# Two-layer modulated network: MLA and differential attention, gated-state mixer, gated FFN

A Trainium2 kernel in Tile, and a series of changes to it. Each change is traced through the code, then its result is given.

The kernel runs two layers over 640 tokens in five tiles of 128, with fp32 matrices split into `hi` and `lo` parts so that three TensorE products stand for one. Weights stream through `wload` into `raw` tiles or reused regions, `wprep` splits them into `hi` and `lo` tiles, and `take` and `done` keep a bounded number live. The FFN in `ffn7` forms each unit from seven products over six stored forms plus one derived form, and accumulates its groups into a DRAM copy of the residual until the final group reads it back into `x`. `ada_gen` is a background generator that computes most of the modulation vectors piece by piece between other work. Tile orders the engines by tracked reads and writes, tile slots are granted per tag in code order, and `load` chains weight loads on the SP queue.

## The inputs

The reference program's inputs, by name, type and shape:

~~~text
x_prompt: float32 [1, 128, 1024]
x_sample: float32 [1, 512, 1024]
cache_mla_ckv: float32 [1, 1, 128, 128]
cache_mla_krope: float32 [1, 1, 128, 32]
cache_diff_k: float32 [1, 1, 4, 128, 128]
cache_diff_v: float32 [1, 1, 4, 128, 128]
state_mlstm_C: float32 [1, 1, 2, 8, 64, 128]
state_mlstm_n: float32 [1, 1, 2, 8, 64]
state_mlstm_m: float32 [1, 1, 2, 8]
c: float32 [1, 1024]
c_ctx: float32 [1024]
w_ada: float32 [2, 1024, 6144]
b_ada: float32 [2, 6144]
g_mix: float32 [2, 1024]
g_ffn: float32 [2, 1024]
w_ffn_in: float32 [2, 1024, 5632]
w_ffn_out: float32 [2, 2816, 1024]
w_in_ab: float32 [1, 1024, 1952]
g_q_lora: float32 [1, 256]
g_kv_lora: float32 [1, 128]
w_uq: float32 [1, 256, 768]
w_ukv: float32 [1, 128, 1024]
diff_lambda: float32 [1, 4, 64]
g_diff_subln: float32 [1, 128]
w_out_ab: float32 [1, 1024, 1024]
w_in_c: float32 [1, 1024, 3104]
b_gate_c: float32 [1, 32]
g_mlstm: float32 [1, 128]
w_out_c: float32 [1, 1024, 1024]
g_final: float32 [1024]
~~~

## The kernel

This version passes the check below. Parts that the changes do not touch are left out, as marked.

~~~python
import math
from contextlib import contextmanager
import numpy as np
import concourse.bass as bass
import concourse.tile as tile
from concourse import mybir
F32 = mybir.dt.float32
F32R = mybir.dt.float32r
BF16 = mybir.dt.bfloat16
AF = mybir.ActivationFunctionType
ALU = mybir.AluOpType
AX = mybir.AxisListType
PSUM = bass.MemoryType.PSUM
NT = 5
TOK = 640
EPS = 1e-6
LAM_INIT = 0.8 - 0.6 * math.exp(-0.3 * 0)
SCALE_A = 96.0 ** -0.5
SCALE_B = 64.0 ** -0.5
ACT_SET = "natural_log_exp_and_others"
ADA_IN = [0, 0, 0, 2, 2, 2, 2, 2, 1, 1, 1, 0, 0]
ADA_VO = [1, 0, 1, 1]
ADA_MLA = {1: 1, 2: 1, 3: 1, 4: 1, 5: 1, 6: 1, 9: 1, 11: 1, 13: 1, 14: 1, 16: 1, 19: 1, 21: 1, 24: 2, 26: 1, 28: 1, 29: 1, 31: 1, 33: 1, 34: 1, 36: 1, 38: 1}
PARTS = [8, 1, 3, 2, 5, 4, 7, 6]
BACK_MLA = {1: 0, 4: 2, 5: 5, 8: 1}
BACK_DIFF = {1: 0, 2: 0, 3: 1, 4: 2, 5: 3, 6: 3, 7: 4, 8: 1}
MAX_BACK = 5
KEY_STACKS = {2: [(0, 0), (0, 1), (1, 0)], 10: [(1, 1)], 11: [(2, 0)], 15: [(2, 1), (3, 0)], 17: [(3, 1)], 16: [(4, 0)], 26: [(4, 1)]}
MERGED_T = {(3, 3): [(2, 1), (4, 1)], (2, 2): [(1, 1)], (1, 3): [(0, 0), (0, 1)], (2, 0): [(1, 0)], (3, 2): [(2, 0), (3, 0), (4, 0)]}
ATT_END = [('begin', 0), ('begin', 2), ('begin', 1), ('step', 4), ('step', 1), ('begin', 3), ('step', 2), ('T', 3), ('step', 0), ('step', 3)]
HEAD_STEP = [('last', -2), ('state', -1), ('scores', 0), ('out0', -1), ('keys', 0), ('weights', 0), ('out1', -1), ('out3', -1), ('pair', 1), ('out2', -1), ('out4', -1), ('decay', 1)]
LOOP_OUT = {(7, 'scores'): [('begin', 0)], (6, 'out3'): [('T', 2)], (7, 'out1'): [('T', 3)], (8, 'out0'): [('T', 4)], (8, 'weights'): [('begin', 1)], (6, 'keys'): [('T', 0)], (6, 'out4'): [('T', 1)], (8, 'out2'): [('begin', 2)], (8, 'decay'): [('begin', 3)]}
OUT_ORDER = [4, 0, 2, 1, 3]
ADA_FFN = [(u, n) for u in (1, 2) for n in (1, 2, 4, 6)] + [(u, n) for u in range(3, 8) for n in (2, 4, 6)][:14]
GROUPS7 = [[(0, 6), (6, 10), (10, 16), (16, 22)], [(0, 6), (6, 12), (12, 18), (18, 22)]]
ORDER7 = [4, 0, 1, 2, 3]
def order7(l, d0, d1):
    us = range(d0 // 2, d1 // 2)
    steps = [(u, n) for u in us for n in range(7)]
    if l == 1 and d0 == 0:
        first = [(0, 0), (0, 1), (1, 0)]
        steps = first + [s for s in steps if s not in first]
    return steps
def build(tc, nc, A):
    from contextlib import ExitStack
    with ExitStack() as ctx:
        _build(ctx, tc, nc, A)
def _build(ctx, tc, nc, A):
    V, S, G, PE, SP = nc.vector, nc.scalar, nc.gpsimd, nc.tensor, nc.sync
    pool = lambda name, bufs, **kw: ctx.enter_context(tc.tile_pool(name=name, bufs=bufs, **kw))
    cp = pool("cp", 1)
    Lp = pool("Lp", 5)
    Wp = pool("Wp", 5)
    Tp = pool("Tp", 7)
    sp = pool("sp", 11)
# ... lines 56 to 58 left out
    xs_dram = dp.tile([TOK, 1024], F32, name="xs_dram", tag="xs")
    xa_dram = [dp.tile([TOK, 1024], F32, name=f"xa_dram{l}", tag=f"xa{l}") for l in range(2)]
    m_dram = dp.tile([64, TOK], F32, name="m_dram", tag="md")
    e_dram = dp.tile([64, 512], F32, name="e_dram", tag="ed")
    cnt = [0]
    def nm(s):
        cnt[0] += 1
        return f"{s}_{cnt[0]}"
    def L(name, dt=F32):
        return Lp.tile([128, 5160], dt, name=nm(name), tag="L")
    def T(cols, name="t", dt=F32):
        return Tp.tile([128, cols], dt, name=nm(name), tag="t")
    def ts(cols, name="ts", dt=F32):
        return sp.tile([128, cols], dt, name=nm(name), tag="ts", bufs=6)
    def sm(cols=1):
        return sp.tile([128, cols], F32, name=nm("s"), tag=f"s{cols}")
    def u1(name="u1"):
        return u1p.tile([128, 512], F32, name=nm(name), tag="u1")
    def u2(name="u2"):
        return u2p.tile([128, 2, 512], F32, name=nm(name), tag="u2")
    def gate_slot(name):
        return cp.tile([128, 2, 1024], F32, name=nm(name), tag="gate")
# ... lines 81 to 83 left out
    ones = cp.tile([128, 1], F32, name="ones")
    eps = cp.tile([128, 1], F32, name="eps")
    V.memset(eps, EPS)
    V.memset(ones, 1.0)
    lnb = cp.tile([128, 1], F32, name="lnb")
    V.memset(lnb, math.log(1.0 - LAM_INIT))
    cT = cp.tile([128, 2, 8], F32, name="cT")
    SP.dma_start(cT, A["cT"])
    ident = cp.tile([128, 128], F32, name="ident")
    SP.dma_start(ident, A["ident"])
    bT = cp.tile([128, 2, 6, 8], F32, name="bT")
    gT = cp.tile([128, 2, 2, 8], F32, name="gT")
    def sigmoid(out, src):
        S.activation(out, src, AF.Exp, scale=-1.0)
        S.activation(out, out, AF.Ln, bias=ones[0:out.shape[0]])
        S.activation(out, out, AF.Exp, scale=-1.0)
    cs = cp.tile([128, 2, 8], F32, name="cs")
# ... lines 101 to 104 left out
    cB = [cp.tile([128, 1024], F32, name=f"cB{c}", tag=f"cB{c}") for c in range(2)]
    vecs = [cp.tile([128, 6, 8, 2], F32, name=f"vecs{l}") for l in range(2)]
    neglam = cp.tile([128, 1], F32, name="neglam")
    def wspecs():
        def chunk(src, nkc):
            for u in range(nkc // 2):
                yield src[:, 2 * u:2 * u + 2, :]
# ... lines 112 to 119 left out
        for l in range(2):
            if l == 1:
                for i in range(8):
                    yield A["winqk"][i]
                for i in range(5):
                    yield from chunk(A[f"winvo{i}"], 8)
            for half in range(2):
                yield from chunk(A["w_oab" if l == 0 else "w_oc"][half], 8)
            for d0, d1 in GROUPS7[l]:
                st = {u: {"u": A["ffs"][l, u], "n": u, "l": l} for u in range(d0 // 2, d1 // 2)}
                for u, step in order7(l, d0, d1):
                    yield st[u], step
                for half in range(2):
                    yield from chunk(A["ffo"][l, half][:, d0:d1, :], d1 - d0)
    NW = [5]
    HELD = 5
    specs = wspecs()
    raws = []
    ready = []
    own7 = [None]
    live = [0]
    loads = []
    def load(raw, src):
        if loads:
            with tc.issue_after(loads[-1]):
                i = SP.dma_start(raw, src)
        else:
            i = SP.dma_start(raw, src)
        loads[:] = [i.ins]
    def wload():
        src = next(specs, None)
        if src is None:
            return False
        live[0] += 1
        if isinstance(src, tuple):
            st, step = src
            first, second = {0: ((0, 0), None), 1: ((0, 1), None), 2: ((1, 0), (1, 1)), 4: ((1, 0), (0, 0)), 6: ((1, 1), None)}.get(step, (None, None))
            if first:
                u = st["n"]
                if step > 1 or st["n"] + st["l"] == 0 or (st["l"], u, step) == (1, 1, 0):
                    raw = Wp.tile([128, 2, 4, 128], F32, name=nm("wr"), tag="raw", bufs=4)
                elif u == 0:
                    raw = cp.tile([128, 2, 4, 128], F32, name=nm("wr"), tag=f"cB{step}")
                else:
                    place = 2 * (u % 2) + step
                    if own7[0] is None:
                        own7[0] = L("own")
                    raw = own7[0][:, place * 1024:(place + 1) * 1024].rearrange("p (d k c) -> p d k c", d=2, c=128)
                st[step] = raw
                load(raw, st["u"][first])
                if second:
                    G.dma_start(raw, st["u"][second], accum_op=ALU.add)
            raws.append(src)
            return True
        raw = Wp.tile(list(src.shape), F32, name=nm("wr"), tag="raw", bufs=4)
        load(raw, src)
        raws.append(raw)
        return True
    def wprep(n=99):
        for _ in range(min(n, len(raws))):
            if n == 99 and live[0] - len(raws) >= HELD:
                break
            raw = src = raws.pop(0)
            if isinstance(raw, tuple):
                st, step = raw
                if step == 3:
                    V.tensor_tensor(out=st[0], in0=st[0], in1=st[2], op=ALU.add)
                    V.tensor_tensor(out=st[1], in0=st[1], in1=st[0], op=ALU.add)
                raw = st[{3: 0, 5: 1}.get(step, step)]
            hi = Wp.tile(list(raw.shape), F32R, name=nm("whi"), tag="hi")
            lo = Wp.tile(list(raw.shape), F32R, name=nm("wlo"), tag="lo")
            S.copy(hi, raw)
            (G if isinstance(src, tuple) and src[1] in (4,) else V).tensor_tensor(out=lo, in0=raw, in1=hi.bitcast(F32), op=ALU.subtract)
            ready.append((hi, lo))
    def wfill(limit=None):
        while live[0] < (limit or NW[0]) and wload():
            wprep()
    def take():
        if not ready:
            wprep(1)
        if not ready:
            wfill(live[0] + 1)
        return ready.pop(0)
    def done(n=1, prep=True):
        live[0] -= n
        if prep:
            wprep()
            wfill()
        else:
            while live[0] < NW[0] and wload():
                pass
    def ada_fin(l, j, ms):
        dst = vecs[l][:, j, ms, :]
        ln = ms.stop - ms.start
        V.tensor_tensor(out=dst, in0=dst, in1=bT[:, l, j, ms].unsqueeze(2).to_broadcast([128, ln, 2]), op=ALU.add)
        if j in (1, 4):
            g = gT[:, 0 if j == 1 else 1, l, ms].unsqueeze(2).to_broadcast([128, ln, 2])
            V.scalar_tensor_tensor(out=dst, in0=dst, scalar=1.0, in1=g, op0=ALU.add, op1=ALU.mult)
    def ada_dot(l, j, m, w, cs_=(0, 1)):
        for c in cs_:
            junk = T(1024, "junk", BF16)
            V.scalar_tensor_tensor(out=junk, in0=w, scalar=1.0, in1=cB[c], op0=ALU.mult, op1=ALU.mult,
                                   accum_out=vecs[l][:, j, m, c:c + 1])
    g_dram = {}
    pend = []
    def ada_gen():
        for l in range(2):
            for j in ((2, 3, 4, 5) if l == 0 else (0, 1, 2, 3, 4, 5)):
                for m in range(8):
                    raw = Wp.tile([128, 1024], F32, name=nm("araw"), tag="raw", bufs=4)
                    load(raw, A["w_adaT"][l, j, m])
                    ada_dot(l, j, m, raw, (0,))
                    yield
                    ada_dot(l, j, m, raw, (1,))
                    if m == 7:
                        ada_fin(l, j, slice(0, 8))
                    if m == 1 and pend:
                        pend.pop()()
                    yield
                def gates_out(l=l, j=j):
# ... lines 240 to 243 left out
                    gd = dp.tile([8, 2, 128], F32, name=nm("gd"), tag=nm("gd"))
# ... lines 245 to 249 left out
        yield
        pend.pop()()
    ada = ada_gen()
    adan = [0]
    def half_ada():
        next(ada, None)
        adan[0] += 0.5
    def bg_ada(n):
        for _ in range(2 * n):
            half_ada()
    def load_gate(l, j):
        while (l, j) not in g_dram:
            bg_ada(1)
        g = gate_slot("g")
        for c in range(2):
            src = g_dram[(l, j)][:, c, :].unsqueeze(0).to_broadcast([128, 8, 128])
            G.dma_start(g[:, c, :].rearrange("p (m d) -> p m d", d=128), src)
        return g
    def mm3(ps, sh, sl, mh, ml, first, last):
        PE.matmul(ps, sh, mh, start=first, stop=False)
        PE.matmul(ps, sh, ml, start=False, stop=False)
        PE.matmul(ps, sl, mh, start=False, stop=last)
    def nat(ps, hh, hl, t, ch, part=None, hook=None):
        n = 8 if part is not None else 2 * len(ch)
        sl = slice(t * 128, (t + 1) * 128)
        for u, (wh, wl) in enumerate(ch):
            if part is not None and part != u // 2:
                continue
            for k2 in range(2):
# ... lines 279 to 282 left out
    def trans_gemm(outs, wh, wl, hh, hl, nkc=8):
        for kc in range(nkc):
            for i, (w_, h_) in enumerate(((wh, hh), (wh, hl), (wl, hh))):
                for ps, sl in outs:
                    PE.matmul(ps, w_(kc), h_[:, kc, sl], start=(kc == 0 and i == 0), stop=(kc == nkc - 1 and i == 2))
    EVEN = [(0, 320), (320, 640)]
    SKEW = [(0, 384), (384, 640)]
    def outs_of(ps2, cuts):
        return [(ps2[:, i, 0:b - a], slice(a, b)) for i, (a, b) in enumerate(cuts)]
    def start_pair(us, wfs, hh, hl, norm_last):
        norm_last()
        for c, (a, b) in enumerate(SKEW):
            for p in range(2):
                trans_gemm([(us[c][:, p, 0:b - a], slice(a, b))], wfs[2 * p], wfs[2 * p + 1], hh, hl)
    def rstd_of(ssq, n, post=None):
        r = sm(ssq.shape[-1])
        S.activation(r, ssq, AF.Ln, bias=eps, scale=1.0 / n)
        S.activation(r, r, AF.Exp, scale=-0.5, **({} if post is None else {"bias": post}))
        return r
    split_ins = []
    @contextmanager
    def after_split():
        with tc.issue_after(split_ins[0]), tc.issue_after(split_ins[1]):
            yield
    def split_hT(f3, hh, hl, ks, t):
        tok = slice(t * 128, (t + 1) * 128)
        a = S.copy(hh[:, ks, tok], f3)
        b = V.tensor_tensor(out=hl[:, ks, tok], in0=f3, in1=hh[:, ks, tok].bitcast(F32), op=ALU.subtract)
        split_ins[:] = [a.ins, b.ins]
    def ssq0(x_ap):
        junk = T(512, "junk", BF16)
        q = sp.tile([128, 1], F32, name=nm("q"), tag="q", bufs=6)
        S.activation(junk, x_ap[:, 0:512], AF.Square, scale=1.0 / 32, accum_out=q)
        V.tensor_scalar_add(q, q, EPS)
        return q
# ... lines 318 to 324 left out
    def norm_a(x_ap, q):
        r = norm_r(x_ap, q)
        xn = []
        for half in range(2):
            b = T(512, "xn")
            src = x_ap[:, half * 512:(half + 1) * 512]
            if half == 0:
                V.tensor_scalar_mul(b, src, r)
            else:
                S.activation(b, src, AF.Copy, scale=r)
            xn.append(b)
        return xn
    def norm_f(xn, t, vec, which):
        c = 0 if t < 4 else 1
        for half in range(2):
            ps = u1("nt")
            for m in range(4):
                PE.transpose(ps[:, m * 128:(m + 1) * 128], xn[half][:, m * 128:(m + 1) * 128], ident)
            f = T(512, "f")
            for m in range(4):
                kc = half * 4 + m
                o_, i_ = f[:, m * 128:(m + 1) * 128], ps[:, m * 128:(m + 1) * 128]
                sc, sh = vec[:, which + 1, kc, c:c + 1], vec[:, which, kc, c:c + 1]
                if half == 0:
                    V.tensor_scalar(out=o_, in0=i_, scalar1=sc, scalar2=sh, op0=ALU.mult, op1=ALU.add)
                else:
                    S.activation(o_, i_, AF.Identity, bias=sh, scale=sc)
            yield f
    def norm_b(xn, t, vec, which, hh, hl):
        for half, f in enumerate(norm_f(xn, t, vec, which)):
            split_hT(f.rearrange("p (m t) -> p m t", t=128), hh, hl, slice(half * 4, half * 4 + 4), t)
    def hT_pair():
        a, b = L("hh", F32R), L("hl", F32R)
        v = lambda z: z[:, 0:5120].rearrange("p (k t) -> p k t", t=640)
        return v(a), v(b)
    class Halves:
        def __init__(self, s):
            self.s, self.tiles = s, {}
        def __getitem__(self, i):
            p, k, tok = i
            if isinstance(k, slice):
                return self.tiles[k.start // 4][:, self.s, :, tok]
            return self.tiles[k // 4][:, self.s, k % 4, tok]
    def mT_tile(src, t, hh, hl, halves=(0, 1)):
        for half in halves:
            ps = u1("mt")
            for m in range(4):
                PE.transpose(ps[:, m * 128:(m + 1) * 128], src[:, (half * 4 + m) * 128:(half * 4 + m + 1) * 128], ident)
            split_hT(ps.rearrange("p (m t) -> p m t", t=128), hh, hl, slice(half * 4, half * 4 + 4), t)
    def residual(ps, t, half, gate, x_old, x_new, c0=0, c1=512):
        cols = slice(half * 512 + c0, half * 512 + c1)
        tmp = T(c1 - c0, "tmp")
        V.tensor_tensor(out=tmp, in0=ps, in1=gate[:, 0 if t < 4 else 1, cols], op=ALU.mult)
        V.tensor_tensor(out=x_new[:, t, cols], in0=tmp, in1=x_old, op=ALU.add)
    def proj_step(ch, t, half, mh, ml, gate, xdram, x, ps=None, hook=None):
        xr = T(512, "xr")
        G.dma_start(xr, xdram[t * 128:(t + 1) * 128, half * 512:(half + 1) * 512])
        begun = ps is not None
        if not begun:
            ps = u1("op")
        nat(ps, mh, ml, t, ch, 1 if begun else None, hook)
        residual(ps, t, half, gate, xr, x)
    def take_n(n):
        return [take() for _ in range(n)]
    FORMS = ["f1", "f2", "t1", "t2", "t3", "f3", "t4"]
    class Forms:
        def __init__(self):
            big = [L("form", F32R) for _ in range(2)]
            r = [b[:, 1280 * i:1280 * (i + 1)] for b in big for i in range(4)]
            for tag, n in (("stp", 3096), ("ph", 2968)):
                z = cp.tile([128, n], F32R, name=nm("form"), tag=tag)
                r += [z[:, 0:1280], z[:, 1280:2560]]
            self.p = {f: tuple(self.view(r[2 * i + j]) for j in range(2)) for i, f in enumerate(FORMS[:6])}
            self.old = {}
        def view(self, z):
            return z.rearrange("p (k t) -> p k t", t=320)
        def split(self, name, f, cols, neg=False, eng=None):
            hi, lo = (z[:, :, cols] for z in self.p[name])
            if neg:
                S.activation(hi, f, AF.Copy, scale=-1.0)
                V.scalar_tensor_tensor(out=lo, in0=f, scalar=-1.0, in1=hi.bitcast(F32), op0=ALU.mult, op1=ALU.subtract)
            else:
                S.copy(hi, f)
                (eng or V).tensor_tensor(out=lo, in0=f, in1=hi.bitcast(F32), op=ALU.subtract)
        def tile(self, xn, t, vec, which):
            f = [z.rearrange("p (m t) -> p m t", t=128) for z in norm_f(xn, t, vec, which)]
            if t < 2:
                self.first(f, slice(t * 128, t * 128 + 128))
                self.old[t] = f[0]
            elif t < 4:
                self.second(self.old.pop(t - 2), f, slice(t * 128 - 256, t * 128 - 128))
            else:
                a, b = ([z[:, :, c:c + 64] for z in f] for c in (0, 64))
                self.first(a, slice(256, 320))
                self.second(a[0], b, slice(256, 320))
        def first(self, f, cols):
            for i in range(2):
                self.split(("f1", "f2")[i], f[i], cols, True)
        def second(self, f, g, cols):
            V.tensor_tensor(out=f, in0=g[0], in1=f, op=ALU.subtract)
            self.split("t1", f, cols)
            V.tensor_tensor(out=f, in0=g[1], in1=f, op=ALU.subtract)
            self.split("t2", f, cols)
            self.split("f3", g[1], cols, True)
            G.tensor_tensor(out=g[0], in0=g[0], in1=g[1], op=ALU.subtract)
            self.split("t3", g[0], cols, eng=G)
        def last(self, hi, lo):
            hi, lo = self.p["t4"] = self.view(hi), self.view(lo)
            for k in range(2):
                ks = slice(2 * k, 2 * k + 2)
                u = v2(T(640, "t4"))
                p = [z[:, ks].bitcast(F32) for n in ("f2", "t2") for z in self.p[n]]
                V.tensor_tensor(out=u, in0=p[0], in1=p[2], op=ALU.add)
                for z in (p[1], p[3]):
                    V.tensor_tensor(out=u, in0=u, in1=z, op=ALU.add)
                S.activation(hi[:, ks], u, AF.Copy, scale=-1.0)
                V.scalar_tensor_tensor(out=lo[:, ks], in0=u, scalar=-1.0, in1=hi[:, ks].bitcast(F32), op0=ALU.mult, op1=ALU.subtract)
    def ffn7(l, forms, norm_last, bg, gate_fn, tile_done):
        gate = x = None
        g2 = [L("g", F32R) for _ in range(2)]
        gh, gl = (z[:, 0:3840].rearrange("p (i t) -> p i t", t=640) for z in g2)
        def product(outs, n, start, stop=True):
            wh, wl = take()
            fh, fl = forms.p[FORMS[n]]
            for e in range(2):
                for k in range(4):
                    for i, (w_, f_) in enumerate(((wh, fh), (wh, fl), (wl, fh))):
                        PE.matmul(outs[e], w_[:, e, k, :], f_[:, k, :], start=(start and k == 0 and i == 0), stop=(stop and k == 3 and i == 2),
                                  skip_group_check=True)
        def silu(d_):
            s = T(640, "sil")
            S.activation(s, d_, AF.Exp)
            S.activation(s, s, AF.Ln, bias=ones)
            S.activation(s, s, AF.Exp, scale=-1.0)
            V.scalar_tensor_tensor(out=s, in0=s, scalar=-1.0, in1=d_, op0=ALU.mult, op1=ALU.mult)
            return s
        def put(s, b, i, half, last):
            V.tensor_tensor(out=s, in0=s, in1=b, op=ALU.mult)
            for c, n, o in ((0, 256, 256 * half), (256, 64, 512 + 64 * half)):
                hi, lo = (g[:, i:i + 2, o:o + n] for g in (gh, gl))
                src = v2(s)[:, :, c:c + n]
                S.copy(hi, src)
                (V if last else G).tensor_tensor(out=lo, in0=src, in1=hi.bitcast(F32), op=ALU.subtract)
        def one(name):
            p = u2(name)[:, :, 0:320]
            return [p[:, e] for e in range(2)], [(slice(0, 2), p)]
        def two(name):
            p = [u1(name)[:, 0:320] for _ in range(2)]
            return p, [(slice(e, e + 1), p[e].unsqueeze(1)) for e in range(2)]
        def add(out, in0, ps):
            for e, p in ps[1]:
                V.tensor_tensor(out=v2(out)[:, e], in0=v2(in0)[:, e], in1=p, op=ALU.add)
        units = {}
        def step(u, n, i, last):
            w = units.setdefault(u, {})
            if n == 0:
                w["X"] = one("ffx")
                product(w["X"][0], 0, True, False)
                w["a1"] = T(640, "a1")
                S.copy(v2(w["a1"]), w["X"][1][0][1])
            elif n == 1:
                Y = two("ffy")
                product(Y[0], 1, True)
                a1 = w.pop("a1")
                if u == 0:
                    norm_last()
                add(a1, a1, Y)
                w["sA"] = silu(a1)
            elif n == 2:
                w["Z"] = (two if u == 0 else one)("ffz")
                product(w["Z"][0], 2, True, False)
            elif n == 3:
                product(w["X"][0], 3, False)
                al = w["al"] = T(640, "al")
                S.copy(v2(al), w.pop("X")[1][0][1])
                w["b2"] = T(640, "b2")
                add(w["b2"], al, w["Z"])
            elif n == 4:
                w["W"] = two("ffw")
                product(w["W"][0], 4, True, False)
                add(w["b2"], w["b2"], w["W"])
                if u == 0:
                    forms.last(*(z[:, 3840:5120] for z in g2))
            elif n == 5:
                product(w["Z"][0], 5, False)
                a2 = T(640, "a2")
                add(a2, w["al"], w.pop("Z"))
                put(silu(a2), w.pop("b2"), i, 1, last)
            else:
                product(w["W"][0], 6, False)
                al = w.pop("al")
                add(al, al, w.pop("W"))
                put(w.pop("sA"), al, i, 0, last)
            done()
        for gi, (d0, d1) in enumerate(GROUPS7[l]):
            for u, n in order7(l, d0, d1):
                step(u, n, 2 * u - d0, 2 * u + 2 == d1)
                if l == 0 and (u, n) in ADA_FFN:
                    bg_ada(1)
            if gate is None:
                gate = gate_fn()
            final = gi == len(GROUPS7[l]) - 1
            if final:
                NW[0] = 5
                own7[0] = None
                x = L("x")[:, 0:5120].rearrange("p (t c) -> p t c", c=1024)
            ffn_out(l, x, gh, gl, final, (d1 - d0) // 2, gate, bg, tile_done)
    def ffn_out(l, x, gh, gl, final, n, gate, bg, tile_done):
        def resid(ps, t, half, c0=0, c1=512):
            cols = slice(half * 512 + c0, half * 512 + c1)
            at = xa_dram[l][t * 128:(t + 1) * 128, cols]
            tmp = T(c1 - c0, "tmp")
            V.tensor_tensor(out=tmp, in0=ps, in1=gate[:, 0 if t < 4 else 1, cols], op=ALU.mult)
            if final:
                V.tensor_tensor(out=x[:, t, cols], in0=tmp, in1=x[:, t, cols], op=ALU.add)
            else:
                G.dma_start(at, tmp, accum_op=ALU.add)
        if final:
            for half in range(2):
                for t in range(NT):
                    cols = slice(half * 512, (half + 1) * 512)
                    G.dma_start(x[:, t, cols], xa_dram[l][t * 128:(t + 1) * 128, cols])
        for half in range(2):
            ch = take_n(n)
            for t in range(NT):
                ps = u1("fo")
                last = final and half == 1
                if l == 1 and last and t == NT - 1:
                    for c0 in (0, 256):
                        p_ = (u1("fo") if c0 else ps)[:, 0:256]
                        nat(p_, gh, gl, t, [(wh[:, :, c0:c0 + 256], wl[:, :, c0:c0 + 256]) for wh, wl in ch])
                        resid(p_, t, half, c0, c0 + 256)
                        tile_done(x, t, half, c0)
                    done(len(ch))
                    continue
                nat(ps, gh, gl, t, ch)
                if t == NT - 1:
                    done(1, not last)
                resid(ps, t, half)
                if final:
                    tile_done(x, t, half)
                bg(t)
                if t == NT - 1:
                    done(len(ch) - 1, not last)
    big = [L("ada")[:, 0:5120].rearrange("p (u c) -> p u c", c=1024) for _ in range(2)]
    by_k = lambda i, m: big[i][:, m % 5, :].rearrange("p (k c) -> p k c", c=128)
    def ada_load(m):
        SP.dma_start(by_k(0, m), A["w_ada0"][m])
        if m < 1:
            SP.dma_start(by_k(1, m), A["w_ada1"][m])
        else:
            SP.dma_start(big[1][:, m % 5, :], A["w_adaT"][0, 1, m])
    SP.dma_start(bT, A["bT"])
    SP.dma_start(gT, A["gT"])
    xin = []
    for t in range(NT):
        if t == 0:
            ada_load(0)
        xt = Wp.tile([128, 1024], F32, name=nm("xin"), tag="hi")
        SP.dma_start(xt, A["x"][t * 128:(t + 1) * 128, :])
        xin.append(xt)
    wload()
# ... lines 587 to 593 left out
    ph = cp.tile([128, 2968], F32, name="ph0", tag="ph")
    o = 0
    def carve(n):
        nonlocal o
        r = ph[:, o:o + n]
        o += n
        return r
# ... lines 601 to 613 left out
    ckc = ts(128, "ckc")
    SP.dma_start(ckc, A["ckvTc"])
    SP.dma_start(lv, A["lam"])
    SP.dma_start(gcq, A["g_q"])
# ... lines 618 to 628 left out
    def silu_rows():
        for c in range(2):
            ps = u2("cB")
            for k in range(8):
                PE.transpose(ps[:, k // 4, (k % 4) * 128:(k % 4 + 1) * 128], cs[:, c, k:k + 1].to_broadcast([128, 128]), ident)
            V.tensor_copy(cB[c], ps.rearrange("p a b -> p (a b)"))
# ... lines 635 to 651 left out
    def to_xnT(t):
        for half in range(2):
            (V.tensor_copy if half else S.copy)(xnT[:, half * 4:half * 4 + 4, t * 128:(t + 1) * 128],
                                                xns[t][half].rearrange("p (m t) -> p m t", t=128))
    def by_pe(j, m):
        ps = pk1[:, 1, 16 * j + 2 * m:16 * j + 2 * m + 2]
        for kc in range(8):
            PE.matmul(ps, by_k(j, m)[:, kc, :], cs[:, :, kc], start=(kc == 0), stop=(kc == 7))
    def by_pe_done(j, m):
        V.tensor_tensor(out=vecs[0][:, j, m, :], in0=pk1[:, 1, 16 * j + 2 * m:16 * j + 2 * m + 2],
                        in1=bT[:, 0, j, m:m + 1].to_broadcast([128, 2]), op=ALU.add)
        if j == 1:
            V.scalar_tensor_tensor(out=vecs[0][:, j, m, :], in0=vecs[0][:, j, m, :], scalar=1.0,
                                   in1=gT[:, 0, 0, m:m + 1].to_broadcast([128, 2]), op0=ALU.add, op1=ALU.mult)
    def dot(m, c):
        ada_dot(0, 1, m, big[1][:, m % 5, :], (c,))
# ... lines 668 to 675 left out
    def low_part(kc):
        V.tensor_tensor(out=hl[:, kc, :], in0=xnT[:, kc, :], in1=hh[:, kc, :].bitcast(F32), op=ALU.subtract)
    ssq, xns = {}, {}
    ENG = mybir.EngineType
# ... lines 680 to 755 left out
    def kcol(t):
        return slice(t * 128, (t + 1) * 128) if t < 4 else slice(640, 768)
    late = []
    def run_late():
        while late:
            late.pop(0)()
# ... lines 762 to 828 left out
    def post_v(ps, t):
        S.copy(dv[:, t].rearrange("p h d -> p (h d)"), ps)
        if t == 4:
            G.dma_start(A["o_dv"].rearrange("h t d -> t h d"), dv[:, t])
# ... lines 833 to 915 left out
    def soft_max(S_ps):
        mx = sm()
        V.tensor_reduce(out=mx, in_=S_ps, axis=AX.XY if len(S_ps.shape) == 3 else AX.X, op=ALU.max, negate=True)
        return mx
    def soft_exp(S_ps, mx, out_p):
        l = sm()
        S.activation(out_p, S_ps, AF.Exp, bias=mx, accum_out=l)
        return l
    def pT(P, nb, PT=None):
        if PT is None:
            PT = T(nb * 128, "PT")
# ... lines 927 to 935 left out
    def k_stack(h, i):
        if i == 0:
            if h < 4:
                kst[h] = Wp.tile([128, 2, 512], F32R, name=nm("kst"), tag="hi" if h < 2 else "lo")
            else:
                kst[h] = Wp.tile([128, 4, 2, 128], F32R, name=nm("kst"), tag="raw", bufs=4)
# ... lines 942 to 945 left out
    def q_stack(t, p):
        q_ = qst[(t, p)] = Wp.tile([128, 2, 512], F32R, name=nm("qst"), tag="raw", bufs=4)
# ... lines 948 to 954 left out
    def mla_item(h, t):
# ... lines 956 to 959 left out
        def scores():
            P = T(640 if t < 4 else 128, "P")
# ... lines 962 to 971 left out
        def trans():
            st["rl"] = sm()
            V.reciprocal(st["rl"], st["l"])
            st["PT"] = pT(st["P"], nb)
        def values():
            ops = u1("av")
            for b in range(nb):
                PE.matmul(ops[:, 0:64], st["PT"][:, b * 128:(b + 1) * 128], vhead[h][:, kb + b, :], start=(b == 0), stop=(b == nb - 1))
            V.tensor_scalar_mul(merged[:, t, h * 64:(h + 1) * 64], ops[:, 0:64], st["rl"])
        return {1: scores, 4: trans, 5: values}
    def diff_item(h, t):
# ... lines 983 to 985 left out
        def scores(i):
            r = slice(i * 64, i * 64 + 64)
            P = T(640 if t < 4 else 128, "P")
# ... lines 989 to 1010 left out
        def trans():
            slot = pt2[h % 2] if nb == 5 and t * 4 + h >= 2 else None
            st["PT"] = pT(st["P"][0], nb, slot)
# ... lines 1014 to 1020 left out
        def rms():
            junk = ts(128, "junk", BF16)
            if h == 0:
                rq[t] = sp.tile([128, 4], F32, name=nm("rq"), tag="q", bufs=6)
            S.activation(junk, merged[:, t, 512 + h * 128:512 + (h + 1) * 128], AF.Square, accum_out=rq[t][:, h:h + 1])
        def last():
            r = rq[t]
            S.activation(r, r, AF.Ln, bias=eps, scale=1.0 / 128)
            S.activation(r, r, AF.Exp, scale=-0.5, bias=lnb)
            m = merged[:, t, 512:1024].rearrange("p (h d) -> p h d", d=128)
            if t in (0, 1, 2, 4):
                G.tensor_tensor(out=m, in0=m, in1=r.unsqueeze(2).to_broadcast([128, 4, 128]), op=ALU.mult)
                G.tensor_tensor(out=m, in0=m, in1=gsub.unsqueeze(1).to_broadcast([128, 4, 128]), op=ALU.mult)
            else:
                for i in range(4):
                    V.scalar_tensor_tensor(out=m[:, i, :], in0=m[:, i, :], scalar=r[:, i:i + 1], in1=gsub, op0=ALU.mult, op1=ALU.mult)
        parts = {1: lambda: scores(0), 2: lambda: scores(1), 3: combine, 4: trans, 5: values, 6: rms}
        if h == 3:
            parts[7] = last
        return parts
    rq = {}
    def pipe(items):
        for k in range(len(items) + MAX_BACK):
            for part in PARTS:
                for i in range(max(0, k - MAX_BACK), min(k + 1, len(items))):
                    back = BACK_DIFF if 2 in items[i] else BACK_MLA
                    if part in items[i] and k - i == back[part]:
                        items[i][part]()
    lp = T(128, "lp")
# ... lines 1050 to 1053 left out
    S.activation(ls, ls, AF.Exp)
    V.tensor_tensor(out=neglam, in0=ls[:, 1:2], in1=ls[:, 0:1], op=ALU.subtract)
    V.tensor_scalar_add(neglam, neglam, -LAM_INIT)
    v_gen(0)
# ... lines 1058 to 1066 left out
    for p in range(4):
        for e in range(2):
            for t in range(NT):
                items.append(mla_item(2 * p + e, t))
                n = 5 * (2 * p + e) + t
                fs = [half_ada] * ADA_MLA.get(n, 0) + [(lambda a=a: k_stack(*a)) for a in KEY_STACKS.get(n, [])]
                if fs:
                    items[-1][8] = lambda fs=fs: [f() for f in fs]
                if e == 1 and p < 3 and t in (0, 2):
                    items.append({1: (lambda p=p: q_gen(p + 1)) if t == 0 else (lambda p=p: k_gen(p + 1))})
                    if p == 2 and t == 2:
                        items[-1][8] = lambda: done(2)
    mh = ml = gate = ch = None
    def alloc_m():
        nonlocal mh, ml, gate, ch
        mh, ml = hT_pair()
        gate = load_gate(0, 2)
    def mt_item(t, half):
        return {1: lambda: mT_tile(merged[:, t, :], t, mh, ml, (half,))}
    x = merged
    firsts = []
    for t in range(4):
        for h in range(4):
            if h % 2 == 0:
                firsts.append(len(items))
            items.append(diff_item(h, t))
            if h == 0:
# ... lines 1094 to 1096 left out
            items += [mt_item(*a) for a in MERGED_T.get((t, h), [])]
    for n, k in enumerate(firsts):
        prev = items[k - 2]
        prev[8] = lambda n=n, f=prev.get(8): (f and f(), q_stack(n // 2, n % 2))
    qs = {}
    acc0 = {}
    def weights0(n):
        nonlocal ch
        if ch is None:
            ch = []
        if len(ch) < n:
            if n == 4:
                NW[0] = 5
                wfill()
            ch += take_n(n - len(ch))
    def begin0(t):
        weights0(2)
        if t % 2 == 0:
            acc0[t], acc0[t + 1] = (lambda p: (p[:, 0, :], p[:, 1, :]))(u2("op"))
        nat(acc0[t], mh, ml, t, ch, 0)
        half_ada()
    def step0(t):
        def f():
            weights0(4)
            proj_step(ch, t, 0, mh, ml, gate, A["x"], x, acc0.get(t))
            qs[t] = ssq0(x[:, t, :])
            if t in order[:2]:
                half_ada()
            if t == order[-1]:
                done(4)
        return {1: f}
    order = [t for what, t in ATT_END if what == "step"]
    for what, t in ATT_END:
        items.append(step0(t) if what == "step" else mt_item(t, 1) if what == "T" else {1: lambda t=t: begin0(t)})
    pipe(items)
    while adan[0] < 24:
        bg_ada(1)
    def second_half7(l, gate, xdram, x):
        vec = vecs[l]
        ch = take_n(4)
        forms = prev = None
        for t in ORDER7:
            def hook(u):
                nonlocal forms
                if u == 2 and prev is not None:
                    if forms is None:
                        forms = Forms()
                    forms.tile(*prev, vec, 3)
# ... lines 1145 to 1149 left out
        return forms, (lambda: forms.tile(*prev, vec, 3))
    NW[0] = 8
    while adan[0] % 1:
        half_ada()
    forms, nl = second_half7(0, gate, A["x"], x)
    nxt = {}
# ... lines 1156 to 1160 left out
        if t > 0:
            if t == 1:
                nxt["h"] = hT_pair()
            norm_b(nxt["xn"], t - 1, vecs[1], 0, *nxt["h"])
        nxt["xn"] = norm_a(x[:, t, :], qs[t])
    def bg0(t):
        if t % 2 == 0 and own7[0] is not None:
            bg_ada(1)
    ffn7(0, forms, nl, bg0, lambda: load_gate(0, 5), tile_done0)
    hh, hl = nxt["h"]
    ph = cp.tile([128, 2968], F32, name="ph1", tag="ph")
    o = 0
    stp = cp.tile([128, 2, 2, 2, 3, 129], F32, name="stp", tag="stp")
    G.memset(stp.rearrange("p a e d k c -> p (a e d k c)"), 0.0)
# ... lines 1175 to 1210 left out
    def gates_a():
# ... lines 1212 to 1215 left out
        V.tensor_scalar_min(gn[:, :, 0:16], gn[:, :, 0:16], 0.0)
        V.tensor_tensor(out=padded(lfn), in0=by_d(gn[:, :, 0:16]), in1=by_d(l), op=ALU.subtract)
        V.tensor_copy(padded(lin), by_d(gn[:, :, 16:32]))
    def gates_b():
        pt = g2["i"] = u2("liT")
        for t in range(NT):
            PE.transpose(flat(pt)[0:64, t * 128:(t + 1) * 128], lin[:, t, :], ident)
    def gates_c():
# ... lines 1224 to 1230 left out
        S.copy(Fr[0:64], flat(pf)[0:64])
        V.tensor_tensor(out=u[0:64], in0=flat(g2["i"])[0:64], in1=Fr[0:64], op=ALU.subtract)
        v3 = lambda ap, r: ap[r].rearrange("p (t c) -> p t c", c=128)
        src = u
        rf, rb = slice(0, 32), slice(32, 64)
        for k, d in enumerate((1, 2, 4, 8, 16, 32, 64)):
            dst = M if k % 2 == 0 else la
            sf, df, sb, db = v3(src, rf), v3(dst, rf), v3(src, rb), v3(dst, rb)
# ... lines 1239 to 1289 left out
    def qp_of(pr, d):
        k = (2 * pr + d) % 4
        return qps[:, k * 512:(k + 1) * 512]
    def load_pair(pr):
# ... lines 1294 to 1300 left out
        for d in range(2):
            E = qp_of(pr, d)
# ... lines 1303 to 1308 left out
    def keys_by_token(pr):
        kns[pr] = Wp.tile([128, 5, 128], F32, name=nm("kn"), tag="raw", bufs=4)
        pt = u2("kn")
        for t in range(NT):
            PE.transpose(flat(pt)[:, t * 128:(t + 1) * 128], kT[:, pr, t * 128:(t + 1) * 128], ident)
        S.copy(kns[pr].rearrange("p t c -> p (t c)"), flat(pt))
    def load_d(h):
        for d in range(2):
            row = d * 32 + h
            D = Ds[(h, d)] = T(640, "D")
# ... lines 1319 to 1335 left out
    VO = [(32, (0, 384), None), (0, (384, 768), None), (0, (768, 1024), (0, 256)), (0, None, (256, 640)), (0, None, (640, 1024))]
    GATES = {(0, 4): gates_a, (1, 1): gates_b, (1, 2): gates_c, (3, 0): gates_d}
# ... lines 1338 to 1366 left out
    def s_mm(h):
        pr, rr = h // 2, rows_of(h)
        st = sts[h] = u2("st")
        for t in range(NT):
            tok = slice(t * 128, (t + 1) * 128)
            PE.matmul(flat(st)[:, tok], kT[rr, pr, tok], qT[rr, pr, tok], start=True, stop=True)
    def s_mul(h):
        st = sts.pop(h)
        for d in range(2):
            D = Ds.pop((h, d))
            PT = PTs[(h, d)] = D.rearrange("p (t c) -> p t c", c=128)
# ... lines 1378 to 1380 left out
    def s_wk(h):
        wk = wk2[h % 2].rearrange("p (t c) -> p t c", c=64)
        wks[h] = [wk[:, 0:5], wk[:, 4:9]]
        for d in range(2):
            D = Ds[(h, d)]
# ... lines 1386 to 1436 left out
    def o_sq(h, t):
        if t == 0:
            hq[h] = sp.tile([128, 5], F32, name=nm("hq"), tag="q", bufs=6)
# ... lines 1440 to 1467 left out
    def half_T(t, half):
        if half not in mh.tiles:
            mh.tiles[half] = ml.tiles[half] = L("m", F32R)[:, 0:5120].rearrange("p (s k t) -> p s k t", s=2, t=640)
        mT_tile(hs[:, t, :], t, mh, ml, (half,))
# ... lines 1472 to 1495 left out
    def tile_done1(x, t, half, c0=None):
        nonlocal gfin
        if gfin is None:
            gfin = cp.tile([128, 1024], F32, name="gfin", tag="cB0")
# ... lines 1500 to 1540 left out
def _swap32(w):
    return w.reshape(w.shape[:-1] + (2, 2, 8))[..., ::-1, :].reshape(w.shape)
def _layout(i):
# ... lines 1544 to 1546 left out
    def nat(w):
        return w.reshape(-1, 128, w.shape[1]).transpose(1, 0, 2)
    def bc(v):
        return np.broadcast_to(v.reshape(1, -1), (128, v.size))
# ... lines 1551 to 1609 left out
    d["cosT"] = np.tile(ct, (4, 1))
    d["sinT"] = np.tile(st, (4, 1))
# ... lines 1612 to 1616 left out
_OUTS = {"o_yp": (128, 1024), "o_ys": (512, 1024), "o_ckv": (128, 128), "o_kr": (128, 32), "o_dk": (4, 128, 128),
         "o_dv": (4, 128, 128), "o_C": (2, 8, 64, 128), "o_n": (2, 8, 64), "o_m": (2, 8)}
def kernel(**inputs):
# ... lines 1620 to 1623 left out
    A = {k: nc.dram_tensor(k, v.shape, mybir.dt.from_np(v.dtype), kind="ExternalInput").ap() for k, v in arrays.items()}
    for k, s in _OUTS.items():
        A[k] = nc.dram_tensor(k, s, F32, kind="ExternalOutput").ap()
# ... lines 1627 to 1633 left out
~~~

## The check

Each version is built for the chip and then run in the instruction-level simulator with its race detector on. The run must end, and the outputs must be finite and agree with the reference within bounds. A version can fail by a data race (a PSUM bank conflict among them), a semaphore race, a deadlock, NaN or inf, wrong values, a read of memory that it has not written, or a refusal by the build. The simulator fills memory that was never written with NaN and refuses most reads of bytes that still belong to an earlier tile. Tile gives a tile its slot at its first write; tiles of one tag take their slots in the order in which the code first writes them, while other ready work may be reordered; a deadlock over slots is found when the kernel is built.

## Change 1, to the kernel above

~~~diff
--- before.py
+++ after.py
@@ -425,9 +425,9 @@
             self.split("t1", f, cols)
             V.tensor_tensor(out=f, in0=g[1], in1=f, op=ALU.subtract)
             self.split("t2", f, cols)
+            V.tensor_tensor(out=g[0], in0=g[0], in1=g[1], op=ALU.subtract)
+            self.split("t3", g[0], cols)
             self.split("f3", g[1], cols, True)
-            G.tensor_tensor(out=g[0], in0=g[0], in1=g[1], op=ALU.subtract)
-            self.split("t3", g[0], cols, eng=G)
         def last(self, hi, lo):
             hi, lo = self.p["t4"] = self.view(hi), self.view(lo)
             for k in range(2):
~~~

In `Forms.second` the difference `g[0] - g[1]` and the `t3` split move ahead of the `f3` split, and the difference and the split's `lo` subtraction run on the Vector engine instead of GpSimd. Two things are to be checked: whether every reader of the original `g[0]` comes before its in-place overwrite, and whether `g[1]` still holds the unmodified normalised tile when the `f3` split reads it.

Apart from the overwrite itself, `second` reads the original `g[0]` on one line, `V.tensor_tensor(out=f, in0=g[0], in1=f, op=ALU.subtract)`. The `t1` and `t2` splits read `f`. `self.old` keeps tiles only for `t < 2`, and `second` takes its `g` from tiles 2, 3 and 4; in tile 4, `first` reads columns 0:64 while `g` is columns 64:128. The overwrite follows that one reader in code, and Tile records the write after the read. Output and `in0` are the same elements, and the Trainium skill's VectorE page gives `tensor_tensor` no 2-port mode, so no second half is written ahead of its read.

`g[1]` is filled in `norm_f` by the `S.activation` of half 1. Inside `second` it stands as `in0`, as `in1` and as the source of the `f3` split; no `out=` names it. `FORMS` puts `t3` in `r[8]`, `r[9]` (tag `stp`) and `f3` in `r[10]`, `r[11]` (tag `ph`), so neither split overwrites the other. No tile is added, and both places hold.

Verdict: it passes the check.

Result: the version passed the check.

## Change 2, to the kernel above

~~~diff
--- before.py
+++ after.py
@@ -189,7 +189,7 @@
             hi = Wp.tile(list(raw.shape), F32R, name=nm("whi"), tag="hi")
             lo = Wp.tile(list(raw.shape), F32R, name=nm("wlo"), tag="lo")
             S.copy(hi, raw)
-            (G if isinstance(src, tuple) and src[1] in (4,) else V).tensor_tensor(out=lo, in0=raw, in1=hi.bitcast(F32), op=ALU.subtract)
+            V.tensor_tensor(out=lo, in0=raw, in1=hi.bitcast(F32), op=ALU.subtract)
             ready.append((hi, lo))
     def wfill(limit=None):
         while live[0] < (limit or NW[0]) and wload():
@@ -227,7 +227,7 @@
             for j in ((2, 3, 4, 5) if l == 0 else (0, 1, 2, 3, 4, 5)):
                 for m in range(8):
                     raw = Wp.tile([128, 1024], F32, name=nm("araw"), tag="raw", bufs=4)
-                    load(raw, A["w_adaT"][l, j, m])
+                    SP.dma_start(raw, A["w_adaT"][l, j, m])
                     ada_dot(l, j, m, raw, (0,))
                     yield
                     ada_dot(l, j, m, raw, (1,))
~~~

The `lo` subtraction for step 4 in `wprep` moves from GpSimd to Vector, and `ada_gen` issues its loads by plain `SP.dma_start` instead of `load`. Two things are to be checked: whether no `ada_gen` load waits for a `raw` slot ahead of a weight load needed to free it, and whether step 4's `lo` reads `raw` after the accumulating DMA has landed.

Tag `raw` has four slots, and its tiles are first written in code order, so an `ada_gen` load cannot pass an earlier weight load of that tag. It can pass only a weight load into another tag, such as the `own` regions. Its slot comes free through the readers of an earlier holder, such as `S.copy(hi, raw)`, the `lo` subtraction and the sums of step 3 in `wprep`, or the two `ada_dot` calls. Tile hands the slot over once those readers are ordered, and each is ordered after the loads it needs. Every load on which the release depends therefore already stands ahead on SP. Weight loads still chain through `loads[-1]`; the change removes ordering edges between loads and adds none that the old chain did not already imply, so no circle forms.

For step 4, `wload` writes `raw` by `load` and then by `G.dma_start(raw, st["u"][second], accum_op=ALU.add)`, both before `wprep` pops the entry. Tile tracks both writes, so `S.copy` and the Vector subtraction wait for the accumulate's completion; the Trainium skill's DMA page says the full count of 16 means landed data. The subtraction also reads `hi`, which puts it after the copy.

Verdict: it passes the check.

Result: the version passed the check.

## Change 3, on top of change 1

This one passes the check and is taken as given; later changes start from it.

~~~diff
--- before.py
+++ after.py
@@ -31,8 +31,7 @@
 HEAD_STEP = [('last', -2), ('state', -1), ('scores', 0), ('out0', -1), ('keys', 0), ('weights', 0), ('out1', -1), ('out3', -1), ('pair', 1), ('out2', -1), ('out4', -1), ('decay', 1)]
 LOOP_OUT = {(7, 'scores'): [('begin', 0)], (6, 'out3'): [('T', 2)], (7, 'out1'): [('T', 3)], (8, 'out0'): [('T', 4)], (8, 'weights'): [('begin', 1)], (6, 'keys'): [('T', 0)], (6, 'out4'): [('T', 1)], (8, 'out2'): [('begin', 2)], (8, 'decay'): [('begin', 3)]}
 OUT_ORDER = [4, 0, 2, 1, 3]
-ADA_FFN = [(u, n) for u in (1, 2) for n in (1, 2, 4, 6)] + [(u, n) for u in range(3, 8) for n in (2, 4, 6)][:14]
-GROUPS7 = [[(0, 6), (6, 10), (10, 16), (16, 22)], [(0, 6), (6, 12), (12, 18), (18, 22)]]
+GROUPS7 = [(0, 6), (6, 12), (12, 18), (18, 22)]
 ORDER7 = [4, 0, 1, 2, 3]
 def order7(l, d0, d1):
     us = range(d0 // 2, d1 // 2)
@@ -125,7 +124,7 @@
                     yield from chunk(A[f"winvo{i}"], 8)
             for half in range(2):
                 yield from chunk(A["w_oab" if l == 0 else "w_oc"][half], 8)
-            for d0, d1 in GROUPS7[l]:
+            for d0, d1 in GROUPS7:
                 st = {u: {"u": A["ffs"][l, u], "n": u, "l": l} for u in range(d0 // 2, d1 // 2)}
                 for u, step in order7(l, d0, d1):
                     yield st[u], step
@@ -179,7 +178,7 @@
         for _ in range(min(n, len(raws))):
             if n == 99 and live[0] - len(raws) >= HELD:
                 break
-            raw = src = raws.pop(0)
+            raw = raws.pop(0)
             if isinstance(raw, tuple):
                 st, step = raw
                 if step == 3:
@@ -189,7 +188,7 @@
             hi = Wp.tile(list(raw.shape), F32R, name=nm("whi"), tag="hi")
             lo = Wp.tile(list(raw.shape), F32R, name=nm("wlo"), tag="lo")
             S.copy(hi, raw)
-            (G if isinstance(src, tuple) and src[1] in (4,) else V).tensor_tensor(out=lo, in0=raw, in1=hi.bitcast(F32), op=ALU.subtract)
+            V.tensor_tensor(out=lo, in0=raw, in1=hi.bitcast(F32), op=ALU.subtract)
             ready.append((hi, lo))
     def wfill(limit=None):
         while live[0] < (limit or NW[0]) and wload():
@@ -227,7 +226,7 @@
             for j in ((2, 3, 4, 5) if l == 0 else (0, 1, 2, 3, 4, 5)):
                 for m in range(8):
                     raw = Wp.tile([128, 1024], F32, name=nm("araw"), tag="raw", bufs=4)
-                    load(raw, A["w_adaT"][l, j, m])
+                    SP.dma_start(raw, A["w_adaT"][l, j, m])
                     ada_dot(l, j, m, raw, (0,))
                     yield
                     ada_dot(l, j, m, raw, (1,))
@@ -398,14 +397,14 @@
             self.old = {}
         def view(self, z):
             return z.rearrange("p (k t) -> p k t", t=320)
-        def split(self, name, f, cols, neg=False, eng=None):
+        def split(self, name, f, cols, neg=False):
             hi, lo = (z[:, :, cols] for z in self.p[name])
             if neg:
                 S.activation(hi, f, AF.Copy, scale=-1.0)
                 V.scalar_tensor_tensor(out=lo, in0=f, scalar=-1.0, in1=hi.bitcast(F32), op0=ALU.mult, op1=ALU.subtract)
             else:
                 S.copy(hi, f)
-                (eng or V).tensor_tensor(out=lo, in0=f, in1=hi.bitcast(F32), op=ALU.subtract)
+                V.tensor_tensor(out=lo, in0=f, in1=hi.bitcast(F32), op=ALU.subtract)
         def tile(self, xn, t, vec, which):
             f = [z.rearrange("p (m t) -> p m t", t=128) for z in norm_f(xn, t, vec, which)]
             if t < 2:
@@ -458,13 +457,13 @@
             S.activation(s, s, AF.Exp, scale=-1.0)
             V.scalar_tensor_tensor(out=s, in0=s, scalar=-1.0, in1=d_, op0=ALU.mult, op1=ALU.mult)
             return s
-        def put(s, b, i, half, last):
+        def put(s, b, i, half):
             V.tensor_tensor(out=s, in0=s, in1=b, op=ALU.mult)
             for c, n, o in ((0, 256, 256 * half), (256, 64, 512 + 64 * half)):
                 hi, lo = (g[:, i:i + 2, o:o + n] for g in (gh, gl))
                 src = v2(s)[:, :, c:c + n]
                 S.copy(hi, src)
-                (V if last else G).tensor_tensor(out=lo, in0=src, in1=hi.bitcast(F32), op=ALU.subtract)
+                V.tensor_tensor(out=lo, in0=src, in1=hi.bitcast(F32), op=ALU.subtract)
         def one(name):
             p = u2(name)[:, :, 0:320]
             return [p[:, e] for e in range(2)], [(slice(0, 2), p)]
@@ -475,7 +474,7 @@
             for e, p in ps[1]:
                 V.tensor_tensor(out=v2(out)[:, e], in0=v2(in0)[:, e], in1=p, op=ALU.add)
         units = {}
-        def step(u, n, i, last):
+        def step(u, n, i):
             w = units.setdefault(u, {})
             if n == 0:
                 w["X"] = one("ffx")
@@ -509,21 +508,21 @@
                 product(w["Z"][0], 5, False)
                 a2 = T(640, "a2")
                 add(a2, w["al"], w.pop("Z"))
-                put(silu(a2), w.pop("b2"), i, 1, last)
+                put(silu(a2), w.pop("b2"), i, 1)
             else:
                 product(w["W"][0], 6, False)
                 al = w.pop("al")
                 add(al, al, w.pop("W"))
-                put(w.pop("sA"), al, i, 0, last)
+                put(w.pop("sA"), al, i, 0)
             done()
-        for gi, (d0, d1) in enumerate(GROUPS7[l]):
+        for gi, (d0, d1) in enumerate(GROUPS7):
             for u, n in order7(l, d0, d1):
-                step(u, n, 2 * u - d0, 2 * u + 2 == d1)
-                if l == 0 and (u, n) in ADA_FFN:
+                step(u, n, 2 * u - d0)
+                if l == 0 and (u, n) in ((1, 4), (1, 6), (2, 2), (2, 4), (2, 6)):
                     bg_ada(1)
             if gate is None:
                 gate = gate_fn()
-            final = gi == len(GROUPS7[l]) - 1
+            final = gi == len(GROUPS7) - 1
             if final:
                 NW[0] = 5
                 own7[0] = None
@@ -1120,8 +1119,7 @@
             weights0(4)
             proj_step(ch, t, 0, mh, ml, gate, A["x"], x, acc0.get(t))
             qs[t] = ssq0(x[:, t, :])
-            if t in order[:2]:
-                half_ada()
+            bg_ada(1)
             if t == order[-1]:
                 done(4)
         return {1: f}
@@ -1164,8 +1162,9 @@
             norm_b(nxt["xn"], t - 1, vecs[1], 0, *nxt["h"])
         nxt["xn"] = norm_a(x[:, t, :], qs[t])
     def bg0(t):
-        if t % 2 == 0 and own7[0] is not None:
-            bg_ada(1)
+        half_ada()
+        if t == 1:
+            half_ada()
     ffn7(0, forms, nl, bg0, lambda: load_gate(0, 5), tile_done0)
     hh, hl = nxt["h"]
     ph = cp.tile([128, 2968], F32, name="ph1", tag="ph")
~~~

## Change 4, on top of change 3

~~~diff
--- before.py
+++ after.py
@@ -225,8 +225,12 @@
         for l in range(2):
             for j in ((2, 3, 4, 5) if l == 0 else (0, 1, 2, 3, 4, 5)):
                 for m in range(8):
-                    raw = Wp.tile([128, 1024], F32, name=nm("araw"), tag="raw", bufs=4)
-                    SP.dma_start(raw, A["w_adaT"][l, j, m])
+                    if own7[0] is None:
+                        raw = Wp.tile([128, 1024], F32, name=nm("araw"), tag="raw", bufs=4)
+                        load(raw, A["w_adaT"][l, j, m])
+                    else:
+                        raw = own7[0][:, 4096:5120]
+                        load(raw, A["w_adaT"][l, j, m])
                     ada_dot(l, j, m, raw, (0,))
                     yield
                     ada_dot(l, j, m, raw, (1,))
@@ -518,11 +522,11 @@
         for gi, (d0, d1) in enumerate(GROUPS7):
             for u, n in order7(l, d0, d1):
                 step(u, n, 2 * u - d0)
-                if l == 0 and (u, n) in ((1, 4), (1, 6), (2, 2), (2, 4), (2, 6)):
+                if l == 0 and (u, n) in ((1, 2), (1, 4), (1, 6), (2, 2), (2, 4), (2, 6), (3, 2), (3, 6)):
                     bg_ada(1)
             if gate is None:
                 gate = gate_fn()
-            final = gi == len(GROUPS7) - 1
+            final = gi == len(GROUPS7[l]) - 1
             if final:
                 NW[0] = 5
                 own7[0] = None
@@ -1119,7 +1123,8 @@
             weights0(4)
             proj_step(ch, t, 0, mh, ml, gate, A["x"], x, acc0.get(t))
             qs[t] = ssq0(x[:, t, :])
-            bg_ada(1)
+            if t in order[:2]:
+                half_ada()
             if t == order[-1]:
                 done(4)
         return {1: f}
@@ -1162,9 +1167,8 @@
             norm_b(nxt["xn"], t - 1, vecs[1], 0, *nxt["h"])
         nxt["xn"] = norm_a(x[:, t, :], qs[t])
     def bg0(t):
-        half_ada()
-        if t == 1:
-            half_ada()
+        if t % 2 == 0 and own7[0] is not None:
+            bg_ada(1)
     ffn7(0, forms, nl, bg0, lambda: load_gate(0, 5), tile_done0)
     hh, hl = nxt["h"]
     ph = cp.tile([128, 2968], F32, name="ph1", tag="ph")
~~~

While `own7[0]` exists, `ada_gen` loads into its columns 4096:5120 through `load`, its calls are rescheduled, and `ffn7` computes `final` from `len(GROUPS7[l])`. Two things are to be checked: whether `final` is true for the last pair in `GROUPS7` and for no other, and whether no `ada_dot` needs those columns once `x` takes its `L` slot.

`GROUPS7` is a flat list of four pairs, so `GROUPS7[l]` is one pair and `len(GROUPS7[l]) - 1` is 1. `final` is true at `gi` 1, for (6, 12), and false for (18, 22).

`bg_ada` runs whole pieces, and those on this `own` tile are all traced before `own7[0] = None`, so no `ada_dot` after that line needs its columns. The tile is still in use: under `NW[0] = 8`, unit 5's last `done()` has loaded six `ffo` chunks plus steps 0 and 1 of unit 6, these two into `own`.

`Lp` has five slots: two forms, read up to unit 10; two `g`, needed by later groups; and `own`, last read when (6, 5) is prepared. `x` is a sixth. Without `x`, `resid` cannot use up its `tmp` tiles and `tile_done0` cannot write `xn`; both are `t` tiles, so later `tmp` tiles and the `a1` of (6, 0) queue behind them. `fo` tiles that no `tmp` has read keep their `u1` slots, the `u1("nt")` tiles of `norm_b` cannot be written, and later `fo` tiles wait. Half 1's three chunks keep three of five `hi` slots. Step (6, 1) uses `two(...)`, also `u1` tiles, and keeps a fourth. Step (6, 3) may write `X` only after `S.copy` has read it into `a1`, and keeps the fifth. (6, 4) gets no `hi`, nor does (6, 5) behind it, so `own` stays held and `x` never gets its slot.

Verdict: it deadlocks.

Result: the version deadlocked.

~~~text
DeadlockException: Deadlock detected!
Tile ph1_8346 (needed by I-8353, InstDMACopy from kernel.py::1191) is waiting for a slot of tag 'ph' of pool 'cp' (bufs=1); all of that tag's slots are held by form_1045_4014.
Tile stp_8347 (needed by I-8348, InstMemset from kernel.py::1177) is waiting for a slot of tag 'stp' (without tag= or offset=, a tile's tag is its name) of pool 'cp' (bufs=1); all of that tag's slots are held by form_1044_4013.
Tile x_1358_6172 (needed by I-6173, InstDMACopy from kernel.py::549) is waiting for a slot of tag 'L' of pool 'Lp' (bufs=5); all of that tag's slots are held by form_1042_4011, form_1043_4012, g_1101_4298, g_1102_4299, own_1095_4283.
[cut]
~~~
